# A change to a kernel

A Trainium2 kernel in raw Bass. Each change is traced through the code before it is run; then its result is given, and at the end why.

## The inputs

From the reference program:

~~~python
D_MODEL = 1024
BATCH = 1
SEQ = 128
DEPTH = 2
DEC_BATCH = 1
DEC_SEQ = 512
PAST_LEN = 128
GRID_W = 64
EPS = 1e-6
HG_HEADS = 8
HG_DK = 64
HG_DV = 64
HG_CHUNK = 32
FORGET_FLOOR = 1e-6
MLA_HEADS = 8
MLA_Q_LORA = 384
MLA_KV_LORA = 256
MLA_NOPE = 64
MLA_ROPE = 32
MLA_V = 64
MLA_SCALE = (MLA_NOPE + MLA_ROPE) ** -0.5
ROPE_AXIS_DIM = MLA_ROPE // 2
ROPE_BASE = 10000.0
Q_BLOCK = 128
MIX_WIDTH = HG_HEADS * HG_DV + MLA_HEADS * MLA_V
IN_WIDTHS = (HG_HEADS * HG_DK, HG_HEADS * HG_DK, HG_HEADS * HG_DK, HG_HEADS * HG_DV, HG_HEADS * HG_DV, MLA_Q_LORA, MLA_KV_LORA, MLA_ROPE)
IN_WIDTH = 3 * HG_HEADS * HG_DK + 2 * HG_HEADS * HG_DV + MLA_Q_LORA + MLA_KV_LORA + MLA_ROPE
PEER_HEADS = 8
PEER_NKEYS = 128
PEER_EXPERTS = PEER_NKEYS * PEER_NKEYS
PEER_DQ = 256
PEER_TOPK = 16
TOK_BLOCK = 128
kernel_name = 'hymba_hgrn2_mla_peer_diffusion_step'
~~~

The reference program's inputs, by name, type and shape:

~~~text
x_prompt: float32 [1, 128, 1024]
x_sample: float32 [1, 512, 1024]
cache_ckv: float32 [1, 2, 128, 256]
cache_kpe: float32 [1, 2, 128, 32]
state_hgrn: float32 [1, 2, 2, 8, 64, 64]
c: float32 [1, 1024]
c_ctx: float32 [1024]
w_ada: float32 [2, 1024, 6144]
b_ada: float32 [2, 6144]
norm_mix: float32 [2, 1024]
w_in: float32 [2, 1024, 3232]
hgrn_lb_logits: float32 [2, 2, 512]
hgrn_norm: float32 [2, 64]
mla_q_norm: float32 [2, 384]
mla_wqb: float32 [2, 384, 768]
mla_kv_norm: float32 [2, 256]
mla_wkvb: float32 [2, 256, 1024]
w_out: float32 [2, 1024, 1024]
norm_ffn: float32 [2, 1024]
peer_wq: float32 [2, 1024, 2048]
peer_keys: float32 [2, 2, 8, 128, 128]
peer_u: float32 [2, 16384, 1024]
peer_v: float32 [2, 16384, 1024]
final_norm: float32 [1024]
~~~

## The kernel

This version passes the check below. Parts that the changes do not touch are left out, as marked.

~~~python
from contextlib import ExitStack
import numpy as np
import concourse.bass as bass
from concourse import mybir
ALU = mybir.AluOpType
ACT = mybir.ActivationFunctionType
AX = mybir.AxisListType
F32 = mybir.dt.float32
I32 = mybir.dt.int32
U32 = mybir.dt.uint32
U8 = mybir.dt.uint8
P = 128
D = 1024
KC = D // P
# ... lines 15 to 18 left out
TILES = (SEQ // P, DEC // P)
PASSES = [(g, l) for l in range(DEPTH) for g in range(2)]
NT = [TILES[g] for g, _ in PASSES]
U0 = [sum(NT[:p]) for p in range(4)]
NU = sum(NT)
H, DK = 8, 64
# ... lines 25 to 29 left out
N_ADA, SECT = 48, 8
# ... lines 31 to 36 left out
CV = 2
WG = 16
NG = P // WG
WCH = 2
HB = P // 2
NCU = H * TOPK // CU
NCV = H * TOPK // CV
LEVELS = (1, 2, 4, 8, 16, 32, 64)
MERGED = 5
LV = len(LEVELS) + 2
SHARED = {(1, 2), (3, 2)}
BATCHES = [[(0, 1)], [(0, 4)], [(0, 1)], [(0, 3), (3, 4)]]
# ... lines 49 to 68 left out
def projections(p, b, lo=0, hi=N_IN):
    t0, t1 = BATCHES[p][b]
# ... lines 71 to 112 left out
def opened(p):
    steps, heads = searched(p, 0), choice(p, 0)
    half = N_WQ // WCH // 2
    first, second, scores = steps[:half], steps[half:2 * half], steps[2 * half:]
    return joined(p, 0) + first + scores[:1] + heads[:1] + second[:2] + heads[1:2] + second[2:] + scores[1:]
def spread(a, b, until=1.0):
    def placed(steps):
        total, at, out = sum(us for _, us in steps), 0.0, []
        for step, us in steps:
# ... lines 122 to 137 left out
def plan():
    def alone(steps):
        return [step for step, _ in steps]
    first = modulations(0, 0, 2 * SECT)
# ... lines 142 to 186 left out
PLAN = plan()
# ... lines 188 to 270 left out
    for step in PLAN + [("end",)]:
# ... lines 272 to 276 left out
PLACE = {step: k for k, step in enumerate(PLAN)}
def before(k, name):
    return TALLY[k].get(name, 0)
def after(step, name):
    return TALLY[PLACE[step] + 1].get(name, 0)
def weight_tiles():
    out = []
    for k, step in enumerate(PLAN):
        name, a = step[0], step[1:]
        it, wu = before(k, "it"), before(k, "wu")
        if name == "ada":
            srcs = [("w_ada", (a[0], a[1]))]
        elif name == "inp":
            p, _, j = a
            l = PASSES[p][1]
            srcs = [("w_in", (l, j))] if j < N_IN - 1 else [("w_in_tail", (l,))]
        elif name == "inc" and a[2] == 0:
            p, j, _ = a
# ... lines 295 to 311 left out
    for k, step in enumerate(PLAN):
        if step[0] in ("u", "v"):
# ... lines 314 to 318 left out
WEIGHTS = weight_tiles()
# ... lines 320 to 332 left out
def gather_slots():
    slots, turns, olds, last, count = [], [], [], {}, {}
    for n, (u, _, _, _) in enumerate(GATHERS):
# ... lines 336 to 346 left out
def build(nc, A, O):
    with ExitStack() as ctx:
# ... lines 349 to 359 left out
        ckvT = hflat[:, 1536:2816].rearrange("p (a b) -> p a b", a=2)
        mT = hflat[:, 3072:4096].rearrange("p (c t) -> p c t", t=P)
        mT2 = hflat[:, 0:1024].rearrange("p (c t) -> p c t", t=P)
        wring = sb("wring", [P, WR, KC, P])
        wqb = sb("wqb", [P, 3, H * DQ])
        wkvb = sb("wkvb", [P, 2, H * P])
# ... lines 366 to 372 stand in the diff
        Uc = hflat[:, 0:2048].rearrange("p (d t n) -> p d t n", d=2, t=4)
        kT = U[:, 0:5120].rearrange("p (h k) -> p h k", h=H)
        vatt = U[:, 5120:7680].rearrange("p (a n) -> p a n", n=512)
        V = sb("V", [P, 4, 512])
        att = V
        GT = sb("GT", [P, 4, 512])
        qpT = GT[:, :, :].rearrange("p a b -> p (a b)").rearrange("p (a t) -> p a t", t=P)
# ... lines 380 to 388 left out
        Pn1 = GT[:, :, :].rearrange("p a b -> p (a b)")[:, 0:1280].rearrange("p (b k) -> p b k", b=2)
# ... lines 390 to 401 left out
        mT0 = wqbf[:, 0:1024].rearrange("p (c t) -> p c t", t=P)
# ... lines 403 to 406 left out
        h2 = sb("h2", [P, 2, D])
        staged = h2[:, 0, 0:6 * HB].bitcast(I32)
        wz = sb("wz", [P, 2 * 32 * WG + 32])
        wvT = sb("wvT", [P, P])
        S = sb("S", [P, 2, 4, DK])
        ident = sb("ident", [P, P])
        mk = sb("mk", [P, 6, HB], U8)
        one = sb("one", [P, 1])
        Dt = sb("Dt", [P, 2, 4, 4])
# ... lines 416 to 475 left out
        C = {name: sem("s_" + name) for name in (
# ... lines 477 to 489 left out
            "lv",
# ... lines 491 to 493 left out
            "hg",
# ... lines 495 to 513 left out
        )}
        consts = [(ident[:, :], A["ident"]), (cond[:, :, :], A["cond"]), (bada[:, :, :], A["b_ada"]),
                  (nrm[:, :, :, :], A["nrm"]), (lbl[:, :, :, :], A["lbl"])]
        rest = [(staged.rearrange("p (d m t) -> p d m t", d=2, t=HB), A["masks"]), (x[:, 1:5, :], A["x"][:, 1:5, :]),
                (rope[:, :, :, :], A["rope"]), (hrow[:, :, :], A["hrow"])]
        CONST = 16 * len(consts)
# ... lines 520 to 531 stand in the diff
            return V[:, 3, 0:QL], GT[:, 3, 0:KVL]
        Asb1 = h2[:, 1, :].rearrange("p (a t) -> p a t", t=P)
        Uc1 = ring[:, GF:GF + 2, :].rearrange("p d (t n) -> p d t n", t=4)
        def normed_in(p, b):
            return hT0 if p == 0 else hT if b == 0 else hT1
        def products_home(p):
# ... lines 538 to 548 left out
        def query_home(p, t, half):
            if (p, t - 1) in SHARED:
                return (o, V)[half][:, :, :].rearrange("p a b -> p (a b)")[:, 512:1536].rearrange("p (a t) -> p a t", t=P)
# ... lines 552 to 554 left out
        def both(a, b):
            return bass.AP(a.tensor, a.offset, [a.ap[0], [b.offset - a.offset, 2], *a.ap[1:]])
        def halves(arr, d, c):
            return arr[:, d].rearrange("p g (n two c) -> p (g n) two c", two=2, c=c)
        def state_in(p, t, d, nt):
            first = t == 0 if d == 0 else t == nt - 1
            src = S[:, d].rearrange("p g n -> p (g n)") if first else products_home(p)[1][:, d, t - 1 if d == 0 else t + 1]
# ... lines 562 to 564 left out
        def _(sp):
            for dst, src in consts:
                sp.dma_start(dst, src).then_inc(s_const, 16)
            n = 0
            for k, step in enumerate(PLAN):
                name, a = step[0], step[1:]
                while n < len(WEIGHTS) and WEIGHTS[n][3] == k:
                    array, index, _, _ = WEIGHTS[n]
                    if W_OLD[n] is not None:
                        which, value = WEIGHTS[W_OLD[n]][2]
                        sp.wait_ge(C[which], value)
# ... lines 576 to 578 left out
                    dst = weight_slot(n)[:, :, 0:src.shape[2]] if src.shape[2] < P else weight_slot(n)
                    sp.dma_start(dst, src).then_inc(s_w[W_SLOT[n]], 16)
                    n += 1
                if name == "x0":
                    sp.dma_start(x[:, 0, :], A["x"][:, 0, :]).then_inc(s_x0, 16)
                elif name == "rest":
                    for dst, src in rest:
                        sp.dma_start(dst, src).then_inc(s_rest, 16)
                elif name == "small":
                    p, = a
                    g, l = PASSES[p]
                    if g:
                        sp.wait_ge(C["it"], after(("score", p - 1, NT[p - 1] - 1, 1), "it"))
                        sp.wait_ge(C["tk"], U0[p])
                        sp.wait_ge(C["tp"], after(("soft", U0[p] - 1), "tp"))
                        sp.dma_start(ckv[:, 0, :], A["cache_ckv"][l]).then_inc(s_sw, 16)
                        sp.dma_start(kpe[:, 0, :], A["cache_kpe"][l]).then_inc(s_sw, 16)
                        sp.dma_start(S[:, :, :, :], A["state"][l]).then_inc(s_sw, 16)
                elif name == "rows":
                    p, = a
                    if p:
                        sp.wait_ge(C["it"], after(("inc", p, N_IN - 1, NT[p] - 1) if p == 1 else
                                                  ("inp", p, len(BATCHES[p]) - 1, N_IN - 1), "it"))
                    qrow, kvrow = gain_rows(p)
                    sp.dma_start(qrow, A["qrow"][PASSES[p][1]]).then_inc(s_row, 16)
                    sp.dma_start(kvrow, A["kvrow"][PASSES[p][1]]).then_inc(s_row, 16)
                elif name == "wb":
                    p, = a
                    g, l = PASSES[p]
                    if p:
                        sp.wait_ge(C["it"], after(("hg", p, NT[p] - 1, LV - 1), "it"))
                    for part_at in range(2):
                        for c in range(2):
                            sp.dma_start(wkvb[:, c, 512 * part_at:512 * (part_at + 1)].rearrange("p (h n) -> p h n", h=H),
                                         A["wkvb"][l][:, c, :].rearrange("p (h n) -> p h n", h=H)[:, :, 64 * part_at:64 * part_at + 64])\
                                .then_inc(s_wb, 16)
                    sp.dma_start(wqb[:, :, :], A["wqb"][l]).then_inc(s_wb, 16)
                elif name == "stores":
                    p, = a
                    g, l = PASSES[p]
                    if not g:
                        sp.wait_ge(C["ia"], after(("hg", p, 0, LV - 1), "ia"))
                        sp.dma_start(O["state"][l], products_home(p)[1][:, :, 0, :].rearrange("p d (g n) -> p d g n", n=DK))\
                            .then_inc(s_Sst, 16)
                        sp.wait_ge(C["cn"], after(("latn", p), "cn"))
                        sp.dma_start(O["ckv"][l], ckv[:, 0, :]).then_inc(s_out, 16)
                        sp.dma_start(O["kpe"][l], kpe[:, 0, :]).then_inc(s_out, 16)
                elif name == "keys":
                    last = max(i for i in range(k) if PLAN[i][0] in ("va", "score"))
                    sp.wait_ge(C["it"], before(last + 1, "it"))
                    sp.dma_start(keysT, A["keys"][PASSES[a[0]][1]]).then_inc(s_keys, 16)
                elif name == "y":
                    i = a[0] - (NU - 5)
                    if i == 0:
                        sp.wait_ge(C["it"], after(("sc", 3, NT[3] - 1, H - 1), "it"))
                        sp.wait_ge(C["td"], before(len(PLAN), "td"))
                        sp.dma_start(frow, A["frow"]).then_inc(s_frow, 16)
                    sp.wait_ge(C["y"], i + 1)
                    sp.dma_start(O["y"][i], yt[:, i % 2, :]).then_inc(s_yst[i % 2], 16)
            sp.wait_ge(s_out, 16 * 4)
            sp.wait_ge(s_Sst, 16 * 2)
            sp.wait_ge(s_yst[0], 16 * 3)
            sp.wait_ge(s_yst[1], 16 * 2)
        @block.gpsimd
        def _(pool):
            pool.iota(iota16[:, :], [[1, TOPK]], base=0, channel_multiplier=0,
                      allow_small_or_imprecise_dtypes=True).then_inc(s_const, 16)
            for n, (u, col, table, _) in enumerate(GATHERS):
# ... lines 647 to 650 left out
                else:
                    rows = eidxT[:, u % 3, token(col):token(col) + 1]
                    if col == 0:
                        pool.wait_ge(C["te"], after(("soft", u), "te"))
                if n == 0:
                    pool.wait_ge(C["it"], after(("score", 0, 0, 0), "it"))
# ... lines 657 to 660 left out
                elif u:
                    pool.wait_ge(C["it"], after(("hgo", 1, NT[1] - 1), "it"))
# ... lines 663 to 670 left out
        def _(pe):
# ... lines 672 to 695 left out
            def transposes(pieces):
                b = bank("te")
                for i, piece in enumerate(pieces):
                    m = piece.shape[1]
                    ins = nc.tensor.transpose(tb[0:m, b, i * P:(i + 1) * P], piece, ident[:, :])
                ins.then_inc(C["tp"], 1)
            def copied():
                pe.wait_ge(C["te"], freed["te"])
            def gate_row(which, g, l):
                b = pair("ia")
                pe.wait_ge(C["id"], after(("ada", l, (3 * which + 3) * SECT - 1), "id"))
# ... lines 707 to 719 left out
            def project(k, p, b, j):
                t0, t1 = BATCHES[p][b]
# ... lines 722 to 726 left out
                if j < 12:
                    n = (t1 - t0) * P
# ... lines 729 to 731 left out
                else:
                    m = P if j < N_IN - 1 else ROPE
                    for t in range(t0, t1):
                        for c in range(KC):
                            ins = nc.tensor.matmul(out[:, (t - t0) * P:(t - t0) * P + m], h[:, c, (t - t0) * P:(t - t0 + 1) * P],
# ... lines 737 to 743 left out
                m = P if j < N_IN - 1 else ROPE
                for c in range(KC):
                    ins = nc.tensor.matmul(out[:, 0:m], hT[:, c, t * P:(t + 1) * P], open_tile[:, c, 0:m],
                                           start=(c == 0), stop=(c == KC - 1))
                ins.then_inc(C["it"], 1)
            def recurrence(k, p, t, m):
# ... lines 750 to 756 stand in the diff
                    pe.wait_ge(C["hk"], before(k, "hk") + int(not same_batch(p, t - 1, t)))
                    out = pair("id")
                    for gg in range(4):
                        for d in range(2):
                            for e, r in enumerate(rows):
# ... lines 762 to 780 stand in the diff
                pe.wait_ge(C["id"], after(("hg", p, t, MERGED), "id"))
                pe.wait_ge(C["ia"], after(("hg", p, t, LV - 2), "ia"))
                for hh in range(H):
                    gg, e = hh // 2, hh % 2
                    ins = nc.tensor.matmul(out[:, hh * DK:(hh + 1) * DK], gated[:, 4 * e + gg, :],
# ... lines 786 to 793 stand in the diff
                        for e in range(2):
                            hh = 2 * gg + e
                            at = 512 + 256 * d + gg * DK
                            ins = nc.tensor.matmul(out[64 * e:64 * e + 64, at:at + DK], KTn[:, d, gg, 64 * e:64 * e + 64],
                                                   V[:, t, hh * DK:(hh + 1) * DK], start=True, stop=True)
                ins.then_inc(C["it"], 1)
            def from_state(k, p, t):
                out = pair("id")
                pe.wait_ge(s_sw, 16 * n_small(p))
                pe.wait_ge(C["S"], before(k, "S"))
                for hh in range(H):
                    gg, e = hh // 2, hh % 2
# ... lines 806 to 812 stand in the diff
                g = PASSES[p][0]
                pe.wait_ge(C["cn"], after(("latn", p), "cn"))
                pe.wait_ge(s_sw, 16 * n_small(p))
                for t in range(NT[p]):
                    transposes([cq[:, t, i * P:(i + 1) * P] for i in range(3)])
                for t in range(NT[p] + g):
                    transposes([ckv[:, t, i * P:(i + 1) * P] for i in range(2)] + [kpe[:, t, :]])
                copied()
            def keys_T(k, p):
                keys = (NT[p] + PASSES[p][0]) * P
                keyed = latents_home(p)[1]
                pe.wait_ge(s_wb, 16 * 5 * (p + 1))
                for two in range(H // 2):
                    b = pair("ia")
                    for k0 in range(0, keys, 512):
                        kn = min(512, keys - k0)
                        for c in range(2):
                            ins = nc.tensor.matmul(b[:, k0:k0 + kn], wkvb[:, c, two * P:(two + 1) * P],
                                                   keyed[:, c, k0:k0 + kn], start=(c == 0), stop=(c == 1))
                    ins.then_inc(C["it"], 1)
            def values(k, p):
                keyed = latents_home(p)[1]
                for t in range(NT[p] + PASSES[p][0]):
                    b = pair("ia")
                    for c in range(2):
                        ins = nc.tensor.matmul(b[:, 0:512], keyed[:, c, t * P:(t + 1) * P], wkvb[:, c, 512:1024],
# ... lines 839 to 861 left out
            def turned(k, p, t, hh):
                kt_n = NT[p] + PASSES[p][0]
                rows = probabilities(p, t)[0][:, hh % 2, :]
                pe.wait_ge(C["ia"], after(("sc", p, t, hh), "ia"))
# ... lines 866 to 868 left out
            def head(k, p, t, hh):
                kt_n = NT[p] + PASSES[p][0]
                b = bank("td")
                pe.wait_ge(C["te"], after(("pt", p, t, hh), "te"))
# ... lines 873 to 890 left out
            def output(k, p, t, i):
                if i == 0:
                    g, l = PASSES[p]
                    gate_row(0, g, l)
                    pe.wait_ge(C["hg"], before(k, "hg"))
# ... lines 896 to 903 left out
                project_chunk(p, t, i, "ia", lambda out, w, m, c: nc.tensor.matmul(
                    out, w, m, start=(c == 0), stop=(c == KC - 1)))
# ... lines 906 to 932 left out
            def sum_v(k, u, c):
# ... lines 934 to 937 left out
                cols = [c * CV + i for i in range(CV)]
                rows = [landed(pe, "peer_v", u, col) for col in cols]
                for half in range(2):
                    for col, row in zip(cols, rows):
                        q, i = (col + 2 * half) % 4, col // 4
                        at = 32 * (col % (2 * WG)) + 31 - i
# ... lines 944 to 967 left out
        def _(act):
# ... lines 969 to 974 left out
            def copy(dst, src, **kw):
                return nc.scalar.activation(dst, src, ACT.Copy, **kw)
            def root(k, dst, src):
                act.wait_ge(C["ms"], before(k, "ms") + 1)
                nc.scalar.activation(dst, src, ACT.Sqrt).then_inc(C["rt"], 1)
            def norm_root(k, p, t, which):
                root(k, st[:, 2:3], st[:, 1:2])
            def norm(k, p, t, which):
                g, l = PASSES[p]
                if t == 0:
                    act.wait_ge(C["mods"], after(("adafin", l, which), "mods"))
                n = before(k, "tp")
                for i in range(2):
                    src = got_t(n + i)
                    for c in range(4):
                        kc = 4 * i + c
                        if which:
                            dst = normed_home(p, t)[:, kc, :]
                        else:
                            b = int(t >= BATCHES[p][0][1])
                            at = (t - BATCHES[p][b][0]) * P
                            dst = normed_in(p, b)[:, kc, at:at + P]
                        ins = nc.scalar.activation(dst, src[:, c, :], ACT.Identity, scale=Am[:, l, which, kc, g:g + 1],
                                                   bias=mods[:, l, 3 * which * KC + kc, g:g + 1])
                    ins.then_inc(C["te"], 1)
                if which:
# ... lines 1001 to 1003 left out
                    for i in range(2):
                        src = got_t(n + 2 + i)
                        copy(h2[:, u % 2, 512 * i:512 * (i + 1)].rearrange("p (c t) -> p c t", t=P), src)\
                            .then_inc(C["te"], 1)
            def project(k, p, b, j):
                g = PASSES[p][0]
                t0, t1 = BATCHES[p][b]
                nt, w = t1 - t0, (t1 - t0) * P
                src = got_pair(before(k, "it"))
                nat = src.rearrange("p (t n) -> p t n", n=P)[:, 0:nt, :]
                cols = slice(t0 * P, t1 * P)
                if j < 4:
                    ins = copy(sigq[:, j, cols], src[:, 0:w], scale=DK ** -0.5)
                elif j < 12:
                    ins = nc.scalar.activation(sigq[:, j, cols], src[:, 0:w], ACT.Sigmoid)
                elif j < 16:
                    ins = copy(V[:, t0:t1, (j - 12) * P:(j - 11) * P], nat)
                elif j < 20:
                    ins = nc.scalar.activation(GT[:, t0:t1, (j - 16) * P:(j - 15) * P], nat, ACT.Silu)
                elif j < 23:
                    ins = copy(cq[:, t0:t1, (j - 20) * P:(j - 19) * P], nat)
                elif j < 25:
                    ins = copy(ckv[:, g + t0:g + t1, (j - 23) * P:(j - 22) * P], nat)
                else:
                    ins = copy(kpe[:, g + t0:g + t1, :], nat[:, :, 0:ROPE])
                ins.then_inc(C["ia"], 1)
            def project_late(k, p, j, t):
                src = got_pair(before(k, "it"))
                g = PASSES[p][0]
                if j < 20:
                    ins = nc.scalar.activation(GT[:, t, (j - 16) * P:(j - 15) * P], src[:, 0:P], ACT.Silu)
                elif j < 23:
                    ins = copy(cq[:, t, (j - 20) * P:(j - 19) * P], src[:, 0:P])
                elif j < 25:
                    ins = copy(ckv[:, g + t, (j - 23) * P:(j - 22) * P], src[:, 0:P])
                else:
                    ins = copy(kpe[:, g + t, :], src[:, 0:ROPE])
                ins.then_inc(C["ia"], 1)
            def modulation(k, l, j):
# ... lines 1043 to 1058 stand in the diff
                if m == 0 and not same_batch(p, t - 1, t):
                    start_tile(k, p, t)
                elif m == LV - 1:
                    if same_batch(p, t, t + 1):
                        start_tile(k, p, t + 1)
                    n = before(k, "tp")
                    for d in range(2):
# ... lines 1066 to 1071 stand in the diff
                    src = got_pair(before(k, "it")).rearrange("p (e m) -> p e m", e=2)[:, :, 0:4 * HB]\
                        .rearrange("p e (g t) -> p e g t", t=HB)
                    to = gated[:, :, :].rearrange("p (e g) t -> p e g t", e=2)
                    if c < HB:
                        act.wait_ge(C["id"], after(("hg", p, t, MERGED), "id"))
                        for i in range(P // c):
                            j = c * (i + 1 - 2 * (i % 2)) % HB
                            ins = copy(to[c * i:c * i + c, :, :, j:j + c], src[c * i:c * i + c, :, :, j:j + c])
                    else:
                        act.wait_ge(C["ia"], after(("hg", p, t, m - 1), "ia"))
                        copy(gated[HB:P, :, HB:P], gated[HB:P, :, 0:HB]).then_inc(C["mv"], 1)
                        copy(to[0:HB, :, :, HB:P], src[0:HB])
                        act.wait_ge(C["mv"], before(k, "mv") + 1)
                        ins = copy(to[HB:P, :, :, 0:HB], src[HB:P])
# ... lines 1086 to 1090 left out
            def latents_T(k, p):
# ... lines 1092 to 1095 left out
                for t in range(NT[p]):
                    copy(turned_q[:, :, t * P:(t + 1) * P], got_t(n)[:, 0:3, :]).then_inc(C["te"], 1)
                    n += 1
                for t in range(NT[p] + PASSES[p][0]):
                    src = got_t(n)
                    n += 1
                    copy(turned_kv[:, :, t * P:(t + 1) * P], src[:, 0:2, :])
                    copy(kT[64:96, :, t * P:(t + 1) * P],
                         src[0:ROPE, 2:3, :].to_broadcast([ROPE, H, P])).then_inc(C["te"], 1)
            def keys_T(k, p):
                keys = (NT[p] + PASSES[p][0]) * P
                for two in range(H // 2):
                    src = got_pair(before(k, "it") + two)
                    copy(kT[0:64, 2 * two, 0:keys], src[0:64, 0:keys])
                    copy(kT[0:64, 2 * two + 1, 0:keys], src[64:128, 0:keys]).then_inc(C["ia"], 1)
            def values(k, p):
                for t in range(NT[p] + PASSES[p][0]):
                    copy(vatt[:, t, :], got_pair(before(k, "it") + t)[:, 0:512]).then_inc(C["ia"], 1)
            def queries(k, p, t):
# ... lines 1115 to 1117 left out
                for i in range(2):
                    copy(turned_queries(p)[0:DQ, 4 * i:4 * i + 4, :], got_t(before(k, "tp") + i)[0:DQ, :, :]).then_inc(C["te"], 1)
# ... lines 1120 to 1130 left out
            def turned(k, p, t, hh):
# ... lines 1132 to 1134 left out
                cols = probabilities(p, t)[1][:, hh % 2]
                if hh >= 2:
                    act.wait_ge(C["tp"], after(("pv", p, t, hh - 2), "tp"))
                copy(cols[:, 0:a, :], got_t(n)[:, 0:a, :]).then_inc(C["te"], 1)
                if kt_n > 4:
                    copy(cols[:, 4, :], got_t(n + 1)[:, 0, :]).then_inc(C["te"], 1)
            def output(k, p, t, step):
# ... lines 1142 to 1144 left out
                for a in served(p, t):
                    for i in range(2):
                        copy(normed_home(p, a)[:, 4 * i:4 * i + 4, :], got_t(n)).then_inc(C["te"], 1)
                        n += 1
                act.wait_ge(C["td"], before(k, "td"))
                act.wait_ge(C["hg"], before(k, "hg"))
                act.wait_ge(C["cn"], before(k, "cn"))
                copy(xn[:, :], got_pair(before(k, "it"))).then_inc(C["ia"], 1)
            def peer_queries(k, p, t, step):
# ... lines 1154 to 1156 left out
                act.wait_ge(C["hg"], before(k, "hg"))
                for n, a in enumerate(served(p, t)):
                    b = got_pair(before(k, "it") + n)
                    copy(query_home(p, a, i), b.rearrange("p (a t) -> p a t", t=P)).then_inc(C["ia"], 1)
            def sub_key_scores(k, p, t, i):
                if t:
                    act.wait_ge(C["eh"], after(("soft", U0[p] + t - 1), "eh"))
# ... lines 1164 to 1166 left out
                copy(SS[:, 8 * i:8 * i + 8, :], b.rearrange("p (a k) -> p a k", k=NK)).then_inc(C["ia"], 1)
            def normed_rows(k, u):
                p = max(q for q in range(4) if U0[q] <= u)
                act.wait_ge(C["te"], after(("norm", p, u - U0[p], 1), "te"))
                for half, freed in enumerate(("xh", "xr")):
                    cols = slice(512 * half, 512 * (half + 1))
                    if u:
                        act.wait_ge(C[freed], u)
                    copy(acc[:, cols], h2[:, u % 2, cols]).then_inc(C["hp"], 1)
            def soft(k, u):
# ... lines 1177 to 1181 left out
                copy(eidxT[:, u % 3, :], src[:, 0, :]).then_inc(C["te"], 1)
            def gelu(k, u):
                act.wait_ge(C["dot"], u + 1)
                nc.scalar.activation(gl[:, :], dot[:, :], ACT.Gelu).then_inc(C["gl"], 1)
                copy(wvT[:, :], got_t(before(k, "tp"))[:, 0, :]).then_inc(C["te"], 1)
# ... lines 1187 to 1189 left out
            def place(u, group):
# ... lines 1191 to 1193 left out
                at = 32 * WG * (group % 2) + 31
                dst = wz[:, at:at + 32 * WG].rearrange("p (i q z) -> p i q z", q=4, z=32)[:, :, :, 0]
                src = wvT[:, :].rearrange("p (q i) -> p i q", q=4)[:, n * group:n * group + n, :]
                copy(dst, src).then_inc(C["wz"], 1)
# ... lines 1198 to 1200 left out
            def finish(k, u):
# ... lines 1202 to 1204 left out
                copy(gate[:, :], b[:, 0:512]).then_inc(C["ra"], 1)
                act.wait_ge(C["rb"], u + 1)
                copy(gate[:, :], b[:, 512:1024]).then_inc(C["ia"], 1)
# ... lines 1208 to 1223 left out
        def _(dve):
# ... lines 1225 to 1231 left out
            def link(ins):
                dve.wait_ge(c_dve, mark(ins))
# ... lines 1234 to 1238 left out
            def normed(k, p, t, which):
# ... lines 1240 to 1246 left out
                if not which and t == BATCHES[p][-1][0] > 0:
                    dve.wait_ge(C["it"], after(("hg", p, t - 1, LV - 1), "it"))
                rms(k, x[:, g + t, :], xn[:, :], st, D)
                v.tensor_scalar(xn[:, :], x[:, g + t, :], st[:, 3:4], None, ALU.mult).then_inc(C["xn"], 1)
            def forget(k, p, b):
                g, l = PASSES[p]
                t0, t1 = BATCHES[p][b]
                if p == 0:
                    link(v.tensor_copy(mk[:, :, :], staged.rearrange("p (m t) -> p m t", t=HB)))
# ... lines 1256 to 1262 stand in the diff
                v.tensor_scalar(f, f, FLOOR, None, ALU.max).then_inc(C["fg"], 1)
            def recurrence(k, p, t, step):
# ... lines 1265 to 1304 stand in the diff
                        .rearrange("p e (g t) -> p e g t", t=HB)
                    where = mk[:, m, :].unsqueeze(1).unsqueeze(1).to_broadcast([P, 2, 4, HB])
                    to = gated[:, :, 0:HB].rearrange("p (e g) t -> p e g t", e=2)
                    if m == 0:
                        if before(k, "o"):
                            dve.wait_ge(C["o"], before(k, "o"))
                        ins = v.tensor_tensor(to, src, where, ALU.mult)
                    else:
                        ins = v.copy_predicated(to, where, src)
                    ins.then_inc(C["id"], 1)
                    dve.wait_ge(C["id"], before(k, "id") + 1)
                if step == LV - 1:
# ... lines 1317 to 1328 stand in the diff
                nt = NT[p]
                _, carried = products_home(p)
                dve.wait_ge(s_sw, 16 * n_small(p))
                dve.wait_ge(C["ia"], after(("hg", p, nt - 1, LV - 1), "ia"))
                tmp = xn[:, 0:512].rearrange("p (d g n) -> p d g n", d=2, n=DK)
                for i in range(nt - 1):
                    tb_ = nt - 1 - i
                    old = S[:, :, :, :] if i == 0 else both(state_in(p, i, 0, nt), state_in(p, tb_, 1, nt))
                    new = both(carried[:, 0, i], carried[:, 1, tb_]).rearrange("p d (g n) -> p d g n", n=DK)
                    decay = both(Dt[:, 0, i], Dt[:, 1, tb_]).unsqueeze(3).to_broadcast([P, 2, 4, DK])
# ... lines 1339 to 1344 left out
            def from_state(k, p, t):
# ... lines 1346 to 1348 left out
                dst = o[:, t, :].rearrange("p (g e n) -> p e g n", e=2, n=DK)
                v.tensor_tensor(dst, src.rearrange("p e (g n) -> p e g n", n=DK), dst, ALU.add).then_inc(C["id"], 1)
                dve.wait_ge(C["id"], before(k, "id") + 1)
            def out_norm(k, p, t):
# ... lines 1353 to 1355 left out
                if t == 0:
                    dve.wait_ge(C["ia"], after(("hg", p, NT[p] - 1, LV - 1), "ia"))
# ... lines 1358 to 1364 left out
                link(v.tensor_tensor(ov, ov, st8[:, 3, :].unsqueeze(2).to_broadcast([P, H, DK]), ALU.mult))
                link(v.tensor_tensor(ov, ov, hrow[:, l, :].unsqueeze(1).to_broadcast([P, H, DK]), ALU.mult))
                v.tensor_tensor(o[:, t, :], o[:, t, :], GT[:, t, :], ALU.mult).then_inc(C["hg"], 1)
# ... lines 1368 to 1376 left out
            def latents(k, p):
# ... lines 1378 to 1380 left out
                if p == 1:
                    dve.wait_ge(C["ia"], after(("inc", p, N_IN - 1, NT[p] - 1), "ia"))
# ... lines 1383 to 1420 left out
            def scores(k, p, t, hh):
# ... lines 1422 to 1424 left out
                if hh >= 2:
                    dve.wait_ge(C["ia"], after(("sc", p, t, hh - 2), "ia"))
                link(v.tensor_reduce(mx[:, hh % 2, :], pp[:, n % 2, 0:keys], AX.X, ALU.max))
                v.tensor_scalar(nb[:, hh % 2, :], mx[:, hh % 2, :], -SCALE, None, ALU.mult).then_inc(C["mx"], 1)
            def head(k, p, t, hh):
                n = before(k, "tp")
                dve.wait_ge(C["ia"], after(("sc", p, t, hh), "ia"))
# ... lines 1432 to 1448 left out
            def topk(k, u, hh):
                l = 0 if u < U0[2] else 1
                p = max(q for q in range(4) if U0[q] <= u)
                if hh in (0, H // 2):
                    dve.wait_ge(C["ia"], after(("score", p, u - U0[p], 2 * hh // H), "ia"))
# ... lines 1454 to 1518 left out
            def finish(k, u):
# ... lines 1520 to 1528 left out
                for lo, at in ((0, 64), (64, 0)):
                    to = xt[lo:lo + 64, 512:1024]
# ... lines 1531 to 1541 left out
            def modulation(k, l, j):
                n, done = before(k, "it") + 1, before(k, "id")
                cols = ([j - 1] if j % SECT else []) + ([j] if j % SECT == SECT - 1 else [])
                for i, col in enumerate(cols):
                    dve.wait_ge(C["it"], n + i + 1)
                    v.tensor_tensor(mods[:, l, col, :], pp[:, (n + i) % 2, 0:2],
                                    bada[:, l, col:col + 1].to_broadcast([P, 2]), ALU.add).then_inc(C["id"], 1)
# ... lines 1549 to 1635 left out
~~~

## The check

Each version is built for the chip and then run in the instruction-level simulator with its race detector on. The run must end, and the outputs must be finite and agree with the reference within bounds. A version can fail by a data race, a semaphore race, a deadlock, NaN or inf, wrong values, a read of memory that it has not written, or a refusal by the build. The simulator fills memory that was never written with NaN and refuses most reads of bytes that still belong to an earlier tile.

## Change 1, to the kernel above

~~~diff
--- before.py
+++ after.py
@@ -366,7 +366,6 @@
         keysT = wkvb[:, :, :].rearrange("p c (s k) -> p (c s) k", k=NK)
         U = sb("U", [P, 7680])
         sigq = U[:, 0:6144].rearrange("p (a t) -> p a t", t=DEC)
-        Kt = U[:, 6144:7168].rearrange("p (d g t) -> p d g t", d=2, t=P)
         wqbf = wqb[:, :, :].rearrange("p a b -> p (a b)")
         Asb = hflat[:, 3072:4096].rearrange("p (a t) -> p a t", t=P)
         hT1 = hflat[:, 2048:3072].rearrange("p (c t) -> p c t", t=P)
@@ -520,12 +519,16 @@
         def weight_slot(n):
             return wring[:, W_SLOT[n]] if W_SLOT[n] < WR else \
                 ring[:, W_SLOT[n] - WR, :].rearrange("p (c n) -> p c n", n=P)
-        def scan_home(p):
-            if p:
-                flat = wqbf[:, 0:1024], wqbf[:, 1024:2048], wkvb[:, 0, :], wkvb[:, 1, :]
-            else:
-                flat = [b[:, 1:3, :].rearrange("p a b -> p (a b)") for b in (V, GT, o)] + [h2[:, 1, :]]
-            return [f.rearrange("p (d g t) -> p d g t", d=2, t=P) for f in flat]
+        def decayed_keys(p, t):
+            flat = wkvb[:, 0, :] if p and t % 2 else U[:, 6144:7168]
+            return flat.rearrange("p (d g t) -> p d g t", d=2, t=P)
+        def block_decays(p):
+            return (wkvb[:, 1, :] if p else h2[:, 1, :]).rearrange("p (d g t) -> p d g t", d=2, t=P)
+        def gated_queries(p, t):
+            flat = wqbf[:, t % 2 * 1024:(t % 2 + 1) * 1024] if p else V[:, 1:3, :].rearrange("p a b -> p (a b)")
+            return flat.rearrange("p (d g t) -> p d g t", d=2, t=P)
+        def side(d):
+            return slice(4 + 4 * d, 8 + 4 * d)
         def gain_rows(p):
             if p:
                 return hflat[:, 2048:2048 + QL], hflat[:, 2048 + QL:2048 + QL + KVL]
@@ -750,7 +753,7 @@
                 lv = before(PLACE["hg", p, t, 0], "lv")
                 cols = slice(t * P, (t + 1) * P)
                 rows = [slice(0, 64), slice(64, 128)]
-                QP, KX, _, _ = scan_home(p)
+                XK, PQ = decayed_keys(p, t), gated_queries(p, t)
                 gated, _ = products_home(p)
                 halves_of = [slice(0, HB), slice(HB, P)]
                 if m == 0:
@@ -762,19 +765,27 @@
                                 for b in halves_of:
                                     at = slice(t * P + b.start, t * P + b.stop)
                                     ins = nc.tensor.matmul(out[b, e * 512 + gg * HB:e * 512 + (gg + 1) * HB],
-                                                           Kt[r, d, gg, b], sigq[r, gg, at], start=(d == 0), stop=(d == 1))
+                                                           XK[r, d, gg, b], sigq[r, gg, at], start=(d == 0), stop=(d == 1))
                     ins.then_inc(C["it"], 1)
                     return
                 if m < LV - 1:
                     out = pair("id" if m <= MERGED else "ia")
                     pe.wait_ge(C["lv"], lv + m)
-                    across = LEVELS[m - 1] == HB
+                    c = LEVELS[m - 1]
+                    across = c == HB
                     for gg in range(4):
                         for e, r in enumerate(rows):
                             for i, b in enumerate(halves_of):
-                                ins = nc.tensor.matmul(out[b, e * 512 + gg * HB:e * 512 + (gg + 1) * HB], KX[r, m % 2, gg, b],
-                                                       QP[r, m % 2, gg, halves_of[1 - i] if across else b],
-                                                       start=True, stop=True)
+                                to = out[b, e * 512 + gg * HB:e * 512 + (gg + 1) * HB]
+                                if across:
+                                    ins = nc.tensor.matmul(to, XK[r, i, gg, b], PQ[r, i, gg, halves_of[1 - i]],
+                                                           start=True, stop=True)
+                                    continue
+                                to = to.rearrange("p (n two c) -> p n two c", two=2, c=c)
+                                for d in range(2):
+                                    asked = PQ[r, d, gg, b].rearrange("p (n two c) -> p n two c", two=2, c=c)
+                                    ins = nc.tensor.matmul(to[:, :, 1 - d, :], XK[r, d, gg, b], asked[:, :, 1 - d, :],
+                                                           start=True, stop=True)
                     ins.then_inc(C["it"], 1)
                     return
                 out = pair("ia")
@@ -786,8 +797,8 @@
                                            V[:, t, hh * DK:(hh + 1) * DK], start=True, stop=True)
                 ins.then_inc(C["o"], 1)
                 pe.wait_ge(C["lv"], lv + LV - 1)
-                transposes([KX[:, 0, gg, :] for gg in range(4)])
-                transposes([QP[:, 0, gg, :] for gg in range(4)])
+                for d in range(2):
+                    transposes([XK[:, d, gg, :] for gg in range(4)])
                 copied()
                 for d in range(2):
                     for gg in range(4):
@@ -806,7 +817,7 @@
                     r = slice(64 * e, 64 * e + 64)
                     for d in range(2):
                         ins = nc.tensor.matmul(out[:, 512 * e + gg * DK:512 * e + (gg + 1) * DK],
-                                               sigq[r, 4 + 4 * d + gg, t * P:(t + 1) * P],
+                                               sigq[r, side(d).start + gg, t * P:(t + 1) * P],
                                                state_in(p, t, d, NT[p])[r, gg, :], start=(d == 0), stop=(d == 1))
                 ins.then_inc(C["it"], 1)
             def latents_T(k, p):
@@ -1043,16 +1054,13 @@
                 copy(part_home(l)[:, j % 2, :], got_pair(before(k, "it"))[:, 0:P]).then_inc(C["ia"], 1)
             def start_tile(k, p, t):
                 cols = slice(t * P, (t + 1) * P)
-                _, _, Pt, Xt = scan_home(p)
+                XK, T = decayed_keys(p, t), block_decays(p)
                 act.wait_ge(C["fg"], before(k, "fg"))
                 act.wait_ge(C["lv"], before(k, "lv"))
-                f = [sigq[:, 4 + 4 * d:8 + 4 * d, cols] for d in range(2)]
                 for d in range(2):
-                    nc.scalar.activation(Kt[:, d], f[d], ACT.Identity, scale=-1.0, bias=one[:, :])
+                    nc.scalar.activation(XK[:, d], sigq[:, side(d), cols], ACT.Identity, scale=-1.0, bias=one[:, :])
                 for d in range(2):
-                    copy(Pt[:, 1 - d], f[d])
-                ins = nc.scalar.activation(Xt[:, :, :, :].rearrange("p d g t -> p (d g) t"), sigq[:, 4:12, cols],
-                                           ACT.Identity, scale=0.0, bias=one[:, :])
+                    ins = copy(T[:, d], sigq[:, side(d), cols])
                 ins.then_inc(C["hk"], 1)
             def recurrence(k, p, t, m):
                 gated, carried = products_home(p)
@@ -1066,6 +1074,9 @@
                         copy(KTn[:, d], got_t(n + d)).then_inc(C["te"], 1)
                     src = got_pair(before(k, "it"))
                     copy(o[:, t, :], src[:, 0:512])
+                    act.wait_ge(C["lv"], before(PLACE["hg", p, t, 0], "lv") + LV - 1)
+                    for d in range(2):
+                        copy(sigq[:, side(d), t * P:(t + 1) * P], gated_queries(p, t)[:, d])
                     copy(carried[:, :, t, :], src[:, 512:1024].rearrange("p (d n) -> p d n", d=2)).then_inc(C["ia"], 1)
                 elif m > MERGED:
                     c = LEVELS[m - 1]
@@ -1256,7 +1267,7 @@
                 dve.wait_ge(C["ia"], before(k, "ia"))
                 for d in range(2):
                     for a in range(4):
-                        f = sigq[:, 4 + 4 * d + a, t0 * P:t1 * P]
+                        f = sigq[:, side(d).start + a, t0 * P:t1 * P]
                         ins = v.tensor_scalar(f, f, omlb[:, d, l, a:a + 1], lb[:, d, l, a:a + 1], ALU.mult, ALU.add)
                 link(ins)
                 f = sigq[:, 4:12, t0 * P:t1 * P]
@@ -1265,40 +1276,28 @@
                 first = PLACE["hg", p, t, 0]
                 lv, it = before(first, "lv"), before(k, "it")
                 cols = slice(t * P, (t + 1) * P)
-                qt = sigq[:, 0:4, cols]
-                QP, KX, Pt, Xt = scan_home(p)
+                XK, PQ, T = decayed_keys(p, t), gated_queries(p, t), block_decays(p)
                 gated, _ = products_home(p)
+                def gate_queries():
+                    f = sigq[:, 4:12, cols].rearrange("p (d g) t -> p d g t", d=2)
+                    q = sigq[:, 0:4, cols].unsqueeze(1).to_broadcast([P, 2, 4, P])
+                    v.tensor_tensor(PQ, f, q, ALU.mult).then_inc(C["lv"], 1)
                 def double(c):
-                    pb, pf, xb, xf = halves(Pt, 0, c), halves(Pt, 1, c), halves(Xt, 0, c), halves(Xt, 1, c)
+                    dve.wait_ge(C["it"], after(("hg", p, t, step), "it"))
                     m = 4 * P // (2 * c)
-                    dst = both(xb[:, :, 1, :], xf[:, :, 0, :])
-                    end = both(pb[:, :, 0, 0:1], pf[:, :, 1, c - 1:c])
-                    link(v.tensor_tensor(dst, dst, end.to_broadcast([P, 2, m, c]), ALU.mult))
-                    dst = both(pb[:, :, 0, :], pf[:, :, 1, :])
-                    end = both(pb[:, :, 1, 0:1], pf[:, :, 0, c - 1:c])
-                    link(v.tensor_tensor(dst, dst, end.to_broadcast([P, 2, m, c]), ALU.mult))
-                def operands(m):
-                    c = LEVELS[m - 1]
-                    if m >= 3:
-                        dve.wait_ge(C["it"], after(("hg", p, t, m - 2), "it"))
-                    elif before(first, "o"):
-                        dve.wait_ge(C["it"], before(first, "it") - 2 + m)
-                    kb = KX[:, m % 2].rearrange("p g (n two c) -> p (g n) two c", two=2, c=c)
-                    qb, q, pb, pf = [arr.rearrange("p g (n two c) -> p g n two c", two=2, c=c)
-                                     for arr in (QP[:, m % 2], qt, Pt[:, 0], Pt[:, 1])]
-                    xb, xf = halves(Xt, 0, c), halves(Xt, 1, c)
-                    v.tensor_tensor(kb[:, :, 0, :], xf[:, :, 0, :], halves(Kt, 0, c)[:, :, 0, :], ALU.mult)
-                    link(v.tensor_tensor(kb[:, :, 1, :], xb[:, :, 1, :], halves(Kt, 1, c)[:, :, 1, :], ALU.mult))
-                    v.tensor_tensor(qb[:, :, :, 0, :], pb[:, :, :, 0, :], q[:, :, :, 0, :], ALU.mult)
-                    v.tensor_tensor(qb[:, :, :, 1, :], pf[:, :, :, 1, :], q[:, :, :, 1, :], ALU.mult).then_inc(C["lv"], 1)
-                def through():
-                    dve.wait_ge(C["it"], after(("hg", p, t, LV - 3), "it"))
-                    v.tensor_copy(Dt[:, 0, t, :], Pt[:, 1, :, P - 1])
-                    v.tensor_copy(Dt[:, 1, t, :], Pt[:, 0, :, 0])
-                    for d in range(2):
-                        v.tensor_tensor(sigq[:, 4 + 4 * d:8 + 4 * d, cols], Pt[:, 1 - d], qt, ALU.mult)
-                    link(v.tensor_tensor(KX[:, 0], Xt[:, 1], Kt[:, 0], ALU.mult))
-                    v.tensor_tensor(QP[:, 0], Xt[:, 0], Kt[:, 1], ALU.mult).then_inc(C["lv"], 1)
+                    if step == len(LEVELS):
+                        v.tensor_tensor(Dt[:, :, t, :], T[:, :, :, 0], T[:, :, :, c], ALU.mult)
+                    tf, tb_ = halves(T, 0, c), halves(T, 1, c)
+                    dst = both(halves(XK, 0, c)[:, :, 0, :], halves(XK, 1, c)[:, :, 1, :])
+                    end = both(tf[:, :, 1, 0:1], tb_[:, :, 0, 0:1])
+                    v.tensor_tensor(dst, dst, end.to_broadcast([P, 2, m, c]), ALU.mult)
+                    dst = both(halves(PQ, 0, c)[:, :, 1, :], halves(PQ, 1, c)[:, :, 0, :])
+                    end = both(tf[:, :, 0, 0:1], tb_[:, :, 1, 0:1])
+                    v.tensor_tensor(dst, dst, end.to_broadcast([P, 2, m, c]), ALU.mult).then_inc(C["lv"], 1)
+                    if step < len(LEVELS):
+                        dve.wait_ge(C["lv"], lv + step + 1)
+                        ends = T[:, :, :, :].rearrange("p d g (n two c) -> p (d g n) two c", two=2, c=c)
+                        link(v.tensor_tensor(ends[:, :, 0, 0], ends[:, :, 0, 0], ends[:, :, 1, 0], ALU.mult))
                 def merge(m):
                     dve.wait_ge(C["it"], it + 1)
                     src = pp[:, it % 2, :].rearrange("p (e m) -> p e m", e=2)[:, :, 0:4 * HB]\
@@ -1317,12 +1316,9 @@
                     return
                 if step == 0:
                     dve.wait_ge(C["hk"], before(k, "hk") + int(not same_batch(p, t - 1, t)))
+                    gate_queries()
                 else:
                     double(LEVELS[step - 1])
-                if step < len(LEVELS):
-                    operands(step + 1)
-                else:
-                    through()
                 if step <= MERGED:
                     merge(step)
             def states(k, p):
~~~

### Trace

1. The hunks in order.
   - Views: `Kt` goes. `scan_home` is replaced by `decayed_keys` (XK: U[:, 6144:7168], or `wkvb[:, 0, :]` for odd t when p > 0), `block_decays` (T: `wkvb[:, 1, :]` or h2[:, 1]), `gated_queries` (PQ: `wqbf` half t % 2, or V[:, 1:3]) and `side`.
   - PE: step 0 reads XK. Levels read XK and PQ, with two strided matmuls per block below level 64. The last step transposes XK[:, 0] and XK[:, 1]. `from_state` indexes through `side`.
   - ACT: `start_tile` fills XK and T. The last step gains an `lv` wait and two copies PQ -> sigq.
   - DVE: `forget` uses `side`. `gate_queries` and a new `double` replace `operands` and `through`, and the `it` waits change.

2. Counting `lv`. LEVELS has 7 entries, so LV = 9 and steps run 0..8. Step 0 gives lv+1, step 1 lv+2, step 4 lv+5 and step 7 lv+8. PE waits `lv + m` for m = 1..7 and `lv + LV - 1` = lv+8 at the end. Eight increments per tile match every wait.

3. Are the values right? At c=1, T holds f, XK holds 1-f and PQ holds f*q. PE step 1 pairs an odd query with the even key forward, with weight f of the query, as needed. `double(1)` multiplies forward keys of the first half by `tf[:, :, 1, 0:1]`, the second half's product, and forward queries of the second half by the first half's product. Backward is mirrored. Then `ends[:, :, 0, 0]` becomes the pair product. At step 4, c=8 and T holds 8-block products. At step 7, c=64 and `Dt` = T[0]*T[64], the whole tile's product. The formulas agree with the old prefix and suffix products.

4. Shapes. For c=1, m=256 and `dst` is [P,2,256,1]; for c=64, m=4 and it is [P,2,4,64]. T is contiguous over 1024, so `(d g n)` merges. `end` is broadcast to the same shape. All operands are fp32 in SBUF starting at partition 0, legal for VectorE and with no quadrant difference.

5. Is part of a PSUM block left unwritten by the split matmuls? For d=0 `to[:, :, 1, :]` is written and for d=1 `to[:, :, 0, :]`: 32 of 64 columns each, together all 64. Both use start=True and nothing accumulates. The Trainium skill's PSUM page says `first_mm` clears bits, not data, so the other columns stay. At level 64, `XK[r, i, gg, b]` with the opposite half's queries takes forward for i=0 and backward for i=1, which is correct.

6. DVE overwriting operands under PE: `double` waits `after(("hg", p, t, step), "it")`, so PE has finished level `step`, and step 0 before it. Within DVE, XK and PQ products only read T; `dve.wait_ge(C["lv"], lv + step + 1)` stands before T is rewritten, and `link` stands before its next read. Step 7 writes no T. `gate_queries` is followed by PE step 1 before `double(1)`, which orders the PQ rewrite. These close.

7. `start_tile(t+1)` runs at tile t's last step while PE may still transpose XK(t). Tiles 0, 1, 2, 3 with p > 0 alternate U, wkvb0, U, wkvb0, so the write hits XK(t-1), whose last PE read was awaited by ACT through `got_pair` one tile earlier. T is single, but `act.wait_ge(C["lv"], before(k, "lv"))` includes tile t's eight increments, so DVE has finished with it. PQ(t+1) lies in the other `wqbf` half, and `hk` carries ACT's earlier copies of tile t-1 to DVE. Closed.

8. First PQ write of a pass, p=1, t=0, at `wqbf[:, 0:1024]`, home of `mT0`: the old `it` wait is gone. DVE waits `hk`, raised by ACT after its earlier `got_pair` copies such as those of `peer_queries`. Those wait on the PE readers, provided they precede in PLAN, whose lines are left out. No fault is shown.

9. sigq in the last step: ACT waits lv+8, so DVE's final PQ and its read of f are done. `states` waits the last `ia`, and PE's `from_state` waits `S`. The copied queries are therefore ready where states feed it. Closed.

10. Who overwrites PQ after the last tile? SP at "wb" for p > 0: `sp.wait_ge(C["it"], after(("hg", p, NT[p] - 1, LV - 1), "it"))`, then five DMAs, the last being `sp.dma_start(wqb[:, :, :], A["wqb"][l])`. `wqbf` is a view of `wqb` (3 * 768 = 2304 elements). For p=1 the last tile is t=3, so PQ is `wqbf[:, 1024:2048]`, inside the destination.

11. Who reads it last? Before the change, PE's transposes of QP and KX, all ahead of that `it`. Now ACT does: `copy(sigq[:, side(d), ...], gated_queries(p, t)[:, d])`. It stands after `src = got_pair(before(k, "it"))` and `copy(o[:, t, :], src[:, 0:512])`, so it begins only after the very increment that releases SP. The completion of these reads is signalled by `ia` from the `carried` copy. SP's wb branch waits on no `ia`.

12. Could something else order them? "stores" waits `ia` only under `if not g`, which does not help p=1 or p=3. "rows" waits `it` of projections. An earlier weight wait on SP could cover it only if it named something later than this `ia`; those PLAN positions are left out, and the explicit `it` wait aims at exactly the end of the scan. The same exposure recurs at p=3, t=3. XK in `wkvb[:, 0]` and T in `wkvb[:, 1]` are last touched by PE and DVE before that `it`, so they are safe.

13. Weighing: counts, algebra and PSUM coverage hold. The one open access is ACT's new read of `wqbf` against the wqb DMA, both released by the same PE increment and ordered by no printed line. A race detector should report it at pass 1 whatever the timing; wrong values could follow only behind that. The forecast is a data race, with the remaining doubt in the unseen PLAN order.

Verdict before the run: it fails with a data race (chance of passing: 14 in 100).

### Result

The version failed with a data race.

~~~text
RaceCondition: Single-core race (core 0)
WRITE(U) without proper synchronization with prior op WRITE(U) which is Activation instruction #113, but this WRITE is only synchronized with Activation instructions through #111.
Prior Instruction I-26409 : ACT Activation wait:S[s_lv]>=8 out=[dt.float32@U_set+2048:[[7680, 128], [512, 4], [1, 128]]] in=[dt.float32@V_set+512:[[2048, 128], [1, 512]], 0, 1, 0] func=ActivationFunctionType.Copy 
Current Instruction I-26416 : ACT Activation out=[dt.float32@U_set+491520:[[7680, 32], [640, 8], [1, 128]]] in=[dt.float32@tb_set+768:[[1024, 32], [0, 8], [1, 128]], 0, 1, 0] func=ActivationFunctionType.Copy  update:S[s_te]++1
~~~

## Trying a fix

The prior op, ACT #113 (I-26409), is the new d=0 copy from V+512 (`gated_queries(0, 0)`) to U+2048, `sigq[:, 4:8, 0:128]`. The current op, I-26416, is the `kT[64:96]` copy of `latents_T`, U+491520 = 64*7680. Both write columns 2560-2687 on partitions 64-95. Likely #111 is the second `KTn` copy, whose `te` PE awaits in `copied()`. `ia` comes only on the later `carried` copy, and nothing makes ACT wait for it. DVE wrote these queries before; the change moved them to ACT. `latents_T` must await that `ia` before its first write, which covers its later writes too. The new copies also read `wqbf` while "wb", released by `it` alone, reloads `wqb` (steps 10-12); it needs the same `ia`.

~~~diff
--- before.py
+++ after.py
@@ -611,4 +611,5 @@
                     if p:
                         sp.wait_ge(C["it"], after(("hg", p, NT[p] - 1, LV - 1), "it"))
+                        sp.wait_ge(C["ia"], after(("hg", p, NT[p] - 1, LV - 1), "ia"))
                     for part_at in range(2):
                         for c in range(2):
@@ -1105,4 +1106,5 @@
                     act.wait_ge(s_Sst, 16 * 2)
                 turned_q, turned_kv = latents_home(p)
+                act.wait_ge(C["ia"], after(("hg", p, NT[p] - 1, LV - 1), "ia"))
                 for t in range(NT[p]):
                     copy(turned_q[:, :, t * P:(t + 1) * P], got_t(n)[:, 0:3, :]).then_inc(C["te"], 1)
~~~

The `ia` increment follows both query copies on ACT, so its wait orders them before the `kT` writes and before the `wqb` reload. ACT has already issued the awaited copy when it reaches `latents_T`, and that copy needs nothing from the later "wb", so no deadlock is expected. No count or space changes. The remaining risk is a further reuse of V or `wqbf` in left-out lines that the first race hid. Chance of passing: 77 in 100.

The patched version passed the check.

The run confirms both waits together: the reported pair is ordered and no further fault shows, though the patched version was not run on a chip. The `wqb` hunk was not tested alone. The patch cures the fault and keeps the whole change. Its "wb" wait also holds the four `wkvb` loads, an overlap given up; it could stand just before `sp.dma_start(wqb`. That ScalarE has already issued the copy rests on left-out PLAN lines.

## Why change 1 failed

The rule comes from the message: two writes of ScalarE also need synchronization where they overlap. Before the change `through` wrote sigq on VectorE before its `lv` increment, and PE waited for that before the transposes whose `tp` ScalarE awaits.

Chip harm is unclear: the Trainium skill's PSUM page calls ScalarE's queue strict FIFO, and a strict queue alone is no proof that the earlier write has landed before the later one. If the two land in order, kT survives.

The trace in hindsight. The forecast was right by a wrong cause: it named the `wqb` DMA against the new read of `wqbf`, not kT over sigq in pass 0.
- Step 9 is false where it ends "Closed.": it checked sigq's readers, not kT, which shares U from element 0 to 5119.
- Step 13 is false in "The one open access" and "should report it at pass 1": another pair was open, reported in pass 0.

The patched version adds an `ia` wait to "wb", so it does not have the fault of steps 10 to 12. No run shows that fault alone. Steps 8 and 12 rested on left-out PLAN lines. The patched version keeps the write of step 8 unchanged, which bears out its conclusion though not the chain of waits it gives.

To carry over. When a write moves to another engine behind the waits that used to publish it, check every alias of its destination in every pass, including passes that never use the value and later writes by the same engine.
